# A change to a kernel

A Trainium2 kernel in raw Bass. Each change is traced through the code before it is run; then its result is given, and at the end why.

## The inputs

From the reference program:

~~~python
D_MODEL = 1024
BATCH = 1
SEQ = 512
DEPTH = 2
ROPE_THETA = 10000.0
QBLOCK = 128
NORM_EPS = 1e-6
NEG_INF = -1e30
MLA_HEADS = 8
MLA_Q_LORA = 384
MLA_KV_LORA = 256
MLA_NOPE = 64
MLA_ROPE = 32
MLA_V = 64
SWA_HEADS = 8
SWA_KV_HEADS = 2
SWA_HD = 64
SWA_WINDOW = 128
DIFF_HEADS = 4
DIFF_HD = 64
FOX_HEADS = 8
FOX_HD = 64
FORGET_BIAS_MEAN = 3.0
EVEN_WIDTH = MLA_HEADS * MLA_V + SWA_HEADS * SWA_HD
ODD_WIDTH = DIFF_HEADS * 2 * DIFF_HD + FOX_HEADS * FOX_HD
EVEN_SPLITS = [MLA_Q_LORA, MLA_KV_LORA, MLA_ROPE, SWA_HEADS * SWA_HD,
               SWA_KV_HEADS * SWA_HD, SWA_KV_HEADS * SWA_HD, EVEN_WIDTH]
ODD_SPLITS = [DIFF_HEADS * 2 * DIFF_HD, DIFF_HEADS * 2 * DIFF_HD, DIFF_HEADS * 2 * DIFF_HD,
              FOX_HEADS * FOX_HD, FOX_HEADS * FOX_HD, FOX_HEADS * FOX_HD, FOX_HEADS, ODD_WIDTH]
EVEN_IN = sum(EVEN_SPLITS)
ODD_IN = sum(ODD_SPLITS)
DEPTH_2 = 1
HEAD_DIM = D_MODEL // 16
NSA_HEADS = 6
NSA_KV_GROUPS = 2
CMP_BLOCK = 32
CMP_STRIDE = 16
def setup_inputs(seed=0):
    out = dict(first_inputs(seed))
    for name, value in second_inputs(seed + 1).items():
        if name != "x":
            out[name + "_2"] = value
    return out
def setup_inputs(seed=0):
    import zlib
    import numpy as np
    out = dict(_drawn_inputs(seed))
    spreads = {}
    factors = {'b_ada': 2.783,
     'g_pre': 4.689,
     'g_post': 5.957,
     'ev_q_norm': 8.0,
     'ev_kv_norm': 8.0,
     'ev_sinks': 8.0,
     'od_subln': 8.0,
     'cmp_pos_2': 8.0,
     'w_ck1_2': 4.346,
     'w_ck2_2': 4.326,
     'hg_norm_w_2': 5.814,
     'rel_bias_2': 4.435}
    for name, (base, spread) in spreads.items():
        noise = np.random.default_rng([zlib.crc32(name.encode()), seed]).standard_normal(out[name].shape)
        drawn = base * np.exp(spread * noise) if base else spread * noise
        out[name] = jnp.asarray(drawn.astype(out[name].dtype))
    for name, factor in factors.items():
        out[name] = (out[name] * factor).astype(out[name].dtype)
    return out
~~~

## The kernel

This version passes the check below. Parts that the changes do not touch are left out, as marked.

~~~python
from contextlib import ExitStack
import math
import numpy as np
import concourse.bass as bass
from concourse import mybir
F32 = mybir.dt.float32
ALU = mybir.AluOpType
ACT = mybir.ActivationFunctionType
AX = mybir.AxisListType
P = 128
D = 1024
S = 512
T = S // P
# ... lines 14 to 17 left out
MN = 64
# ... lines 19 to 23 left out
CB, CS = 32, 16
NC = (S - CB) // CS + 1
# ... lines 26 to 29 left out
CLAMP = 80.0
NLEV = 7
HB = 64
HP = 3
GW = NLEV * HB
ADA = 3 * D
def bucket_onehots():
    dist = np.arange(-511, 513)
    n = np.maximum(dist, 0)
    large = 16 + (np.log(np.maximum(n, 1).astype(np.float32) / np.float32(16))
                  / np.float32(math.log(128 / 16)) * np.float32(16)).astype(np.int32)
    b = np.where(n < 16, n, np.clip(large, 0, 31))
    b = np.where(dist < 0, 32, b)
    fwd = (np.arange(33)[:, None] == b[None, :]).astype(np.float32)
    return np.ascontiguousarray(fwd[:, 1022:382:-1])
def constants():
    c = {}
    for name, dim in (("head", 64), ("lat", RD)):
        inv = 1.0 / (np.float32(10000.0) ** (np.arange(0, dim, 2, dtype=np.float32) / np.float32(dim)))
        ang = np.arange(S, dtype=np.float32)[:, None] * inv[None, :].astype(np.float32)
        cos, sin = np.cos(ang).astype(np.float32), np.sin(ang).astype(np.float32)
        c[f"cos_{name}"] = np.concatenate([cos, cos], 1)
        c[f"sin_{name}"] = np.concatenate([-sin, sin], 1)
    q, k = np.arange(P)[:, None], np.arange(P)[None, :]
    zero = np.zeros((P, S - P), np.float32)
    c["causal"] = np.concatenate([zero, np.where(k <= q, 0, NEG).astype(np.float32)], 1)
    c["strict"] = np.concatenate([zero, np.where(k < q, 0, NEG).astype(np.float32)], 1)
    c["window"] = np.concatenate([np.where(k > q, 0, NEG), np.where(k <= q, 0, NEG)], 1).astype(np.float32)
    c["ident"] = np.eye(P, dtype=np.float32)
    lev = []
    s, t = np.arange(P)[:, None] % HB, np.arange(HB)[None, :]
    for l in range(NLEV - 1):
        h = 1 << l
        lev.append((s // (2 * h) == t // (2 * h)) & (s % (2 * h) < h) & (t % (2 * h) >= h))
    lev.append(s == t)
    c["levels"] = np.concatenate(lev, 1).astype(np.float32)
    end = np.arange(NC) * CS + CB - 1
    ok = (np.arange(S)[:, None] >= end[None, :]).astype(np.float32)
    c["cmp_ok"] = ok
    c["onehot_r"] = bucket_onehots()
    return c
def finish_tile(L, i):
# ... lines 72 to 88 stand in the diff
     (("w", "fk"), [("fk", m) for m in range(4)]),
     (("w", "fv"), [("fv", i) for i in range(T)]),
     (("w", "gate1", 1), [("gate1", 1, i) for i in range(T)]),
     (("wo", 1, 0), []),
     (("wo", 1, 1), finish_tile(1, 0) + finish_tile(1, 1) + finish_tile(1, 2) + next_input(2, 0))],
    [(("w", "nz"), [("nz", i) for i in range(1, T)]),
     (("w", "sbqk"), [("sbq", 0), ("sbq", 1), ("sbk", 0), ("sbk", 1)]),
     (("w", "sbvz"), [("sbvz", i) for i in range(T)]),
     (("w", "hf"), [("hf", m) for m in range(3)]),
     (("w", "hz"), [("hz", i) for i in range(T)]),
# ... lines 99 to 108 stand in the diff
    names = [t for _, tiles in FILLERS[L] for t in tiles]
    counts, done = [], []
    for n, steps in SPREAD[L]:
        mine, names = names[:n], names[n:]
        ends, total = [], 0
        for t in mine:
            total += UNITS.get(t[0], KT)
            ends.append((total, t))
        at = 0
        for k in range(1, steps + 1):
            upto = total * k // steps
            counts.append(upto - at)
            done.append([t for e, t in ends if at < e <= upto])
            at = upto
    assert not names
    return counts, done
# ... lines 125 to 131 stand in the diff
    def transposes(name):
        jobs.extend((name, i) for i in range(T))
    def last_tile(L):
        jobs.extend(finish_tile(L, T - 1))
        chunk_end[("wo", L, 0)] = chunk_end[("wo", L, 1)] = len(jobs)
        for i in LEFT[L]:
            jobs.extend(next_input(L + 1, i))
    def fillers(L):
        for name, tiles in FILLERS[L]:
            chunk(name, tiles)
    jobs.append(("cols",))
    for c in range(4):
        if c == 3:
            jobs.extend(("hT", 0, k) for k in range(HT_FIRST))
        chunk(("ada", 0, c), [("adas", 0, c)])
        jobs.append(("adac", 0, c))
    jobs.extend(("hT", 0, k) for k in range(HT_FIRST, KT))
    chunk(("w", "cq"), [("cq", i) for i in range(T)])
    chunk(("w", "ckv"), [("ckv", i) for i in range(T)])
    jobs.append(("relrow", 0))
    jobs.append(("relrow", 1))
    transposes("cqT")
    transposes("ckvT")
    for w, t in (("uq", "mqT"), ("ukv", "mkT")):
        u = []
        for i in range(T + 1):
            if i < T:
                u += [(w, i, 0), (w, i, 1)]
            if i >= 1:
                u += [(t, i - 1, 0), (t, i - 1, 1)]
        chunk(("w", w), u)
    def with_transposes(a, b, ahead=()):
        u = []
        for i in range(T):
            if i == T - 1:
                u.extend(ahead)
            u.append((a, i))
            if i >= 1:
                u.append((b, i - 1))
        return u + [(b, T - 1)]
    chunk(("w", "sq"), with_transposes("sq", "sqT"))
    chunk(("w", "skv"), with_transposes("skv", "skT"))
    jobs.append(("gate0", 0, 0))
    fillers(0)
    last_tile(0)
    chunk(("w", "dq"), with_transposes("dq", "dqT", next_input(1, T - 1)))
    chunk(("w", "dk"), with_transposes("dk", "dkT"))
    chunk(("w", "dv"), [("dv", i) for i in range(T)])
    jobs.extend([("gate1", 0, 0), ("gate1", 0, 1)])
    fillers(1)
    last_tile(1)
    chunk(("w", "kvc"), [("vs", i) for i in range(T - 1)] + next_input(2, T - 1)
          + [("kc",), ("vc",), ("ks",), ("vs", T - 1)])
    chunk(("w", "kw"), [("kw",)] + [("vwg", i) for i in range(T)])
    chunk(("w", "nq"), [("nq", m) for m in range(3)])
    chunk(("w", "ck1"), [("ckh",)])
    chunk(("w", "cv1"), [("cvh",)])
    jobs.extend([("kcT",), ("vcT", 0), ("vcT", 1), ("nz", 0)])
    fillers(2)
    chunks.extend([("wo", 2, 0), ("wo", 2, 1)])
    for c in range(T + 1):
        if c < T - 1:
            jobs.append(("kbT", c))
        if c:
            jobs.extend([("mT", 2, c - 1, 0), ("mT", 2, c - 1, 1), ("y", 2, c - 1, 0), ("y", 2, c - 1, 1)])
        if c < T - 1:
            jobs.append(("st", c))
    chunk_end[("wo", 2, 0)] = chunk_end[("wo", 2, 1)] = len(jobs)
    return jobs, chunks, chunk_end
def attention_plan(L):
    groups = []
    if L == 0:
        for i in range(T):
            groups += [(kind, i, [[(kind, h, i)] for h in range(NH)]) for kind in ("mla", "swa")]
    elif L == 1:
        groups += [("dif", i, [[("dif", 2 * h, i), ("dif", 2 * h + 1, i)] for h in range(DH)]) for i in range(T)]
        groups += [("fox", i, [[("fox", h, i)] for h in range(NH)]) for i in range(T)]
    else:
        for i in range(T):
            groups += [(kind, i, [[(kind, h, i)] for h in range(NSH)]) for kind in ("cmp", "sel", "win")]
        groups += [("sb", i, [[("sb", h, i)] for h in range(SBH)]) for i in range(T)]
# ... lines 213 to 218 stand in the diff
HG_EARLY = (78, 84)
LOOK = 2
_CONSTS = ["cos_head", "sin_head", "cos_lat", "sin_lat", "causal", "strict", "window", "ident",
           "levels", "cmp_ok", "onehot_r"]
def two_block_kernel(nc, A, C, out):
    jobs, chunks, chunk_end = pr_plan()
    prn = {name: n for n, name in enumerate(jobs)}
    beside = {t for L in range(3) for _, tiles in FILLERS[L] for t in tiles}
    beside |= {("gate0", 0, 0), ("gate1", 0, 0), ("gate1", 0, 1), ("nz", 0)}
    bank_of, nth, per_bank, turn = [], [], [0] * 8, [0, 0]
    for name in jobs:
        few = name in beside or name[0] in ("kbT", "st") or name[:2] in (("mT", 2), ("y", 2))
        b = turn[few] % (2 if few else 8)
        turn[few] += 1
        per_bank[b] += 1
        bank_of.append(b)
        nth.append(per_bank[b])
    with ExitStack() as ctx:
        def sb(name, shape):
            return ctx.enter_context(nc.sbuf_tensor(name, shape, F32))
        def bank(name):
            return ctx.enter_context(nc.psum_tensor(name, [P, 512], F32))
        def sem(name):
            return ctx.enter_context(nc.semaphore(name))
        PR = [bank(f"PR{i}") for i in range(2)]
        SCB = ctx.enter_context(nc.psum_tensor("SC", [P, 1024], F32))
        PTB = ctx.enter_context(nc.psum_tensor("PT", [P, 1024], F32))
        SC = [SCB[:, 0:512], SCB[:, 512:1024]]
        PT = [PTB[:, 0:512], PTB[:, 512:1024]]
        GB = [v[:, :].rearrange("p (r n) -> p r n", r=2) for v in (SCB, PTB)]
        OB = [bank(f"OB{i}") for i in range(2)]
        JB = PR + SC + PT + OB
        ring = sb("ring", [P, RING, WCOLS])
        x = sb("x", [P, T, D])
        hT = sb("hT", [P, KT, S])
        tok = sb("tok", [P, T, D])
        stage = sb("stage", [P, 3072])
        pts = sb("pts", [P, 2, 512])
        t1 = sb("t1", [P, 512])
        t2 = sb("t2", [P, 512])
        d1 = sb("d1", [P, 512])
# ... lines 260 to 287 left out
        lamr = sb("lamr", [P, 4, 64])
        lam = sb("lam", [P, 8])
        subln = sb("subln", [P, 2 * MN])
        rsum = sb("rsum", [P, 16, NH])
        nmax = sb("nmax", [P, 16, NH])
        esink = sb("esink", [P, 16, NH])
        fbias = sb("fbias", [NH, 1])
        fr = sb("fr", [P, 16])
        lam_ss = sb("lam_ss", [P, T])
        arena = sb("arena", [P, 17984])
        def carve(sizes):
            at, got = 0, {}
            for name, shape, rows in sizes:
                n = int(np.prod(shape))
                v = arena[0:rows, at:at + n]
                if len(shape) == 2:
                    v = v.rearrange("p (a b) -> p a b", a=shape[0])
                if len(shape) == 3:
                    v = v.rearrange("p (a b c) -> p a b c", a=shape[0], b=shape[1])
                got[name] = v
                at += n
            assert at <= 17600, at
            return got
        a0 = carve([("mqT", (NH, S), MQ), ("mkT", (NH, S), MQ), ("mV", (T, NH * MN), P),
                    ("sqT", (4, S), P), ("skT", (S,), P), ("sV", (T, P), P), ("krr", (T, RD), P),
                    ("cqT", (3, S), P), ("ckvT", (2, S), P)])
        a1 = carve([("dqT", (DH, S), P), ("dkT", (DH, S), P), ("dV", (T, 512), P),
                    ("fqT", (NH, S), MN + 2), ("fkT", (NH, S), MN + 2), ("fV", (T, 512), P)])
        a2 = carve([("nqT", (3, S), P), ("ksT", (S,), P), ("kwT", (S,), P), ("vs", (T, P), P),
                    ("vw", (T, P), P), ("B", (NSH, S), P), ("sbq", (2, S), P), ("sbk", (2, S), P),
                    ("sbv", (T, 256), P), ("hgt", (T * NSH * NC,), P), ("hq", (3, S), P),
                    ("key", (3, S), P), ("b", (3, S), P), ("hi", (T, 384), P),
                    ("gates", (T, 18), P), ("kcT", (NC,), P), ("vc", (NG, MN), NC),
                    ("cmpok", (T, NC), P), ("hk", (NG * NC,), P), ("hv", (NG * NC,), P),
                    ("ck2", (MN,), P), ("cv2", (MN,), P)])
        kvC = {n: arena[:, o:o + 1024].rearrange("p (g t) -> p g t", g=NG)
               for n, o in (("k", 6656), ("v", 7680))}
        relrow = arena[0:NSH, 16384:17024]
        onehot_r = arena[0:33, 17024:17664]
        tbl = arena[0:33, 17664:17664 + NSH]
        blk = {"k": stage[:, 0:992].rearrange("p (c n) -> p c n", c=16),
# ... lines 329 to 335 stand in the diff
        att = [att_all[:, 256 * n:256 * n + 256].rearrange("p (r t) -> p r t", r=2) for n in range(2)]
        ybuf2 = spare[:, 0:2048].rearrange("p (b n) -> p b n", b=2)
        kbT = arena[:, 6144:6528]
        dec = [arena[:, 6528 + 4 * r:6531 + 4 * r] for r in range(2)]
        state = arena[:, 6656:7040].rearrange("p (m e) -> p m e", m=3)
        hgnorm = arena[:, 17600:17984]
        gm = stage[:, 0:2 * GW].rearrange("p (r n) -> p r n", r=2)
        levels = grow[:, 0:GW]
        lng = arena[:, 7680:8704]
        lnb = arena[:, 8704:9728]
        cqn = stage[:, 0:1536].rearrange("p (i n) -> p i n", i=T)
        ckvn = stage[:, 1536:2560].rearrange("p (i n) -> p i n", i=T)
        qtok = stage[:, 0:1536].rearrange("p (b n) -> p b n", b=2)
        ktok = stage[:, 1536:3072].rearrange("p (b n) -> p b n", b=2)
        rtok = stage[:, 0:1024].rearrange("p (b n) -> p b n", b=2)
        rktok = stage[:, 1024:1280].rearrange("p (b n) -> p b n", b=2)
        bgate = arena[:, 13440:14464]
        gpost = arena[:, 14464:15488]
        strip_sums = [arena[:, 15488:16000], arena[:, 17408:17920]]
        grows = [arena[:, 16384:17408], grow]
        zm = stage[:, 0:1024].rearrange("p (b n) -> p b n", b=2)
        pb = stage[:, 1024:3072].rearrange("p (b n) -> p b n", b=NP)
        frow = arena[0:NH, 16384:16896]
        nfrow = arena[0:NH, 16896:17408]
        pr_done = sem("pr_done")
        pr_free = [sem(f"pr_free{i}") for i in range(8)]
        w_in = [sem(f"w_in{i}") for i in range(RING)]
        v_in = sem("v_in")
        x_in = sem("x_in")
        c_in = sem("c_in")
        oh_in = sem("oh_in")
        row_in = sem("row_in")
        l1_in = sem("l1_in")
        l2_in = sem("l2_in")
        hg_in = sem("hg_in")
        ln_in = sem("ln_in")
        frow_in = sem("frow_in")
        rel_out = sem("rel_out")
        rep_out = sem("rep_out")
        rel_in = sem("rel_in")
        y_out = sem("y_out")
        act_seq = sem("act_seq")
# ... lines 378 to 429 left out
        for L in range(3):
            for g, (kind, i, vus) in enumerate(plan[L]):
                for j, sus in enumerate(vus):
                    v_no[L, g, j] = len(v_units)
                    for su in sus:
                        s_no[su] = len(s_units)
                        s_units.append((L, g, su, len(v_units)))
                    v_units.append((L, g, j, sus))
# ... lines 438 to 440 left out
        for v, e in enumerate(v_units):
            if e[3][0][0] in ("dif", "cmp"):
                post_no[v] = len(post_no)
        def steps(L):
            mine = [v for v, e in enumerate(v_units) if e[0] == L]
            s_all = [s for s, e in enumerate(s_units) if e[0] == L]
# ... lines 447 to 496 left out
        def take(eng, name):
            p = prn[name]
            eng.wait_ge(pr_done, p + 1)
# ... lines 500 to 509 left out
                eng.wait_ge(pr_free[b], nth[last])
        def freed(eng, name):
            p = prn[name]
            eng.wait_ge(pr_free[bank_of[p]], nth[p])
        def used(eng, name):
            eng.wait_ge(pr_done, prn[name] + 1)
        OFF1 = {n: o for n, o in zip(("dq", "dk", "dv", "fq", "fk", "fv", "ff", "gate"),
                                     (0, 512, 1024, 1536, 2048, 2560, 3072, 3080))}
        def wsrc(w, c0, n):
            return w[:, c0:c0 + n].rearrange("(k p) n -> p k n", p=P)
        def chunk_parts(name):
            kind = name[0]
            if kind == "ada":
                return KT, 512, [(slice(0, 512), wsrc(A["w_ada"][name[1]], 512 * name[2], 512))]
            if kind == "wo":
                w = {0: A["ev_w_out"][0], 1: A["od_w_out"][0], 2: A["w_out_2"][0]}[name[1]]
                return KT, 512, [(slice(0, 512), wsrc(w, 512 * name[2], 512))]
            n = name[1]
            ev, od, w2 = A["ev_w_in"][0], A["od_w_in"][0], A["w_in_2"][0]
            if n in ("uq", "ukv"):
                w = A["ev_w_uq"][0] if n == "uq" else A["ev_w_ukv"][0]
                return w.shape[0] // P, w.shape[1], [(slice(0, w.shape[1]), wsrc(w, 0, w.shape[1]))]
            if n in ("ck1", "cv1"):
                w = A["w_ck1_2" if n == "ck1" else "w_cv1_2"][0]
                return 16, P, [(slice(0, P), wsrc(w, 0, P))]
            if n == "nq":
                w = w2[:, 0:384].rearrange("(k p) (g m d) -> m p k g d", p=P, g=NG, m=3)
                return KT, 384, [((m, g), w[m][:, :, g, :]) for m in range(3) for g in range(NG)]
            at = {"cq": (ev, 0, 384), "ckv": (ev, 384, 288), "sq": (ev, 672, 512), "skv": (ev, 1184, 256),
                  "kvc": (w2, 384, 512), "kw": (w2, 896, 274), "nz": (w2, 1170, 384),
                  "sbqk": (w2, 1554, 512), "sbvz": (w2, 2066, 512), "hq": (w2, 2578, 384),
                  "hf": (w2, 2962, 384), "hi": (w2, 3346, 384), "hz": (w2, 3730, 384)}
            if n in at:
                w, c0, n_ = at[n]
            elif n == "gate0":
                w, c0, n_ = ev, 1440 + 512 * name[2], 512
            elif n == "gate1":
                w, c0, n_ = od, OFF1["gate"] + 512 * name[2], 512
            else:
                w, c0, n_ = od, OFF1[n], 8 if n == "ff" else 512
            return KT, n_, [(slice(0, n_), wsrc(w, c0, n_))]
        schedule = [filler_schedule(L) for L in range(3)]
# ... lines 552 to 564 stand in the diff
        scr = nc.dram_tensor("rel_rows", [NSH, P, 640], F32, kind="Internal").ap()
        block = ctx.enter_context(nc.Block())
# ... lines 567 to 574 stand in the diff
                    sp.dma_start(gpost, rows(A["g_post"], D)).then_inc(row_in, 16)
                    drained(sp, ("relrow", 1))
                    sp.dma_start(one, relrow).then_inc(rel_out, 16)
                if c == ("ada", 0, 5):
                    sp.wait_ge(rel_out, 16)
                    sp.dma_start(scr, bass.AP(one.tensor, one.offset, [[640, NSH], [0, P], [1, 640]])).then_inc(rep_out, 16)
                if c == ("ada", 1, 4):
                    drained(sp, ("adag", 0, 1))
                    sp.dma_start(bgate, rows(A["b_ada"], D, ADA + 2 * D)).then_inc(row_in, 16)
                    sp.dma_start(gpost, rows(A["g_post"], D, D)).then_inc(row_in, 16)
                for where, src in chunk_parts(c)[2]:
                    if isinstance(where, tuple):
# ... lines 587 to 593 stand in the diff
                    sp.dma_start(a2["B"], bass.AP(scr.tensor, scr.offset + P - 1,
                                                  [[639, P], [640 * P, NSH], [1, S]])).then_inc(rel_in, 16)
            for i in range(T):
                sp.wait_ge(x_s, 2 * T + i + 1)
                sp.dma_start(out[0, i * P:i * P + P, :], x[:, i, :]).then_inc(y_out, 16)
            sp.wait_ge(y_out, 16 * T)
        @block.tensor
        def _(pe):
            count = [0]
            def begin(name):
                p = prn[name]
                assert p == count[0], (name, p, count[0])
                count[0] += 1
                if nth[p] > 1:
# ... lines 608 to 614 stand in the diff
                    mm = pe.matmul(dst, lhs(k), rhs(k), start=(k == 0), stop=(k == K - 1))
                return mm
            def token_major(name, W, i, c0, n, src=hT, K=KT):
                b = begin(name)
                contract(b[:, 0:n], lambda k: src[:, k, i * P:i * P + P], lambda k: W[:, k, c0:c0 + n],
                         K).then_inc(pr_done, 1)
            def feature_major(name, W, c0, m=P):
                b = begin(name)
                contract(b[0:m, :], lambda k: W[:, k, c0:c0 + m], lambda k: hT[:, k, :], KT).then_inc(pr_done, 1)
            def transposes(name, srcs, m=P):
                b = begin(name)
                for j, s in enumerate(srcs):
                    tr = pe.transpose(b[0:m, j * P:j * P + P], s, ident[:, :])
                tr.then_inc(pr_done, 1)
            FEATURE = {"fq": P, "fk": P, "ff": NH, "sbq": P, "sbk": P, "hf": P, "hq": P}
            WIDTH = {"nz": 384, "hi": 384, "hz": 384}
            def ready_input(L, i):
                if L == 2:
                    pe.wait_ge(x_s, T + i + 1)
                else:
                    pe.wait_ge(xn_s, T + i + 1)
            def mixed_ready(L, i):
                for g in range(2):
                    freed(pe, ("mT", L, i, g))
            def input_ready(L, i):
                for g in range(2):
                    freed(pe, ("hT", L, i, g))
            def tile_matmuls(name):
                kind = name[0]
                if kind in ("mT", "hT"):
                    L, i, g = name[1:]
                    if kind == "mT" and g == 0:
                        pe.wait_ge(ob_free, g_no[L, 2 * i + 1 if L == 0 else T + i] + 1)
                    if kind == "hT":
                        ready_input(L, i)
                    rows_ = x if name[:2] == ("hT", 2) else tok
                    transposes(name, [rows_[:, i, (4 * g + j) * P:(4 * g + j + 1) * P] for j in range(4)])
                    yield
                    return
                if kind == "y":
                    L, i, h = name[1:]
                    mixed_ready(L, i)
                W = None if kind in ("adac", "adag") else weights(("wo", L, h) if kind == "y" else chunk_of[name])
                b = begin(name)
                if kind == "adac":
                    freed(pe, ("adas", *name[1:]))
                    sums = strip_sums[STRIP_CHUNKS.index(name[1:]) % 2]
                    for m in range(4):
                        mm = pe.matmul(b[:, m:m + 1], sums[:, m * P:m * P + P], pick[:, :], start=True, stop=True)
                    mm.then_inc(pr_done, 1)
                    yield
                    return
                if kind == "adag":
                    freed(pe, ("adas", name[1], name[2] + 4))
                    sums = strip_sums[STRIP_CHUNKS.index((name[1], name[2] + 4)) % 2]
                    pe.matmul(b[:, :], pick[:, :].to_broadcast([P, P]), sums, start=True,
                              stop=True).then_inc(pr_done, 1)
                    yield
                    return
                if kind == "adas":
                    w = P // STRIPS
                    for k in range(KT):
# ... lines 677 to 679 left out
                        if k == KT - 1:
                            mm.then_inc(pr_done, 1)
# ... lines 682 to 684 left out
                for k in range(KT):
# ... lines 686 to 694 left out
                    if k == KT - 1:
                        mm.then_inc(pr_done, 1)
# ... lines 697 to 707 left out
            def attention(L):
                def values(v):
# ... lines 710 to 718 left out
                    for n, vb in enumerate(blocks):
# ... lines 720 to 729 left out
                for r, (v, (_, g, j, sus), new) in enumerate(steps(L)):
# ... lines 731 to 762 left out
            def output_tile(i):
                for g in range(2):
                    b = begin(("mT", 2, i, g))
                    for j in range(4):
# ... lines 767 to 770 left out
                        if j == 3:
                            tr.then_inc(pr_done, 1)
                        yield
                drained(pe, ("mT", 2, i, 1))
                for h in range(2):
                    W = weights(("wo", 2, h))
                    b = begin(("y", 2, i, h))
                    for k in range(KT):
                        mm = pe.matmul(b[:, :], hT[:, k, i * P:i * P + P], W[:, k, :], start=(k == 0), stop=(k == KT - 1))
                        if k == KT - 1:
                            mm.then_inc(pr_done, 1)
                        yield
            def last_tile(L):
# ... lines 784 to 787 left out
                for name in finish_tile(L, T - 1):
                    whole_tile(name)
                for i in LEFT[L]:
                    for name in next_input(L + 1, i):
# ... lines 792 to 794 left out
            pe.transpose(b[:, 0:77], vrows[:, :], ident[0:77, 0:77]).then_inc(pr_done, 1)
            pe.wait_ge(pool_seq, 1)
            pe.wait_ge(cond_s, 1)
            for c in range(4):
                if c == 3:
                    make_hT(upto=HT_FIRST)
                W = weights(("ada", 0, c))
                b = begin(("adas", 0, c))
# ... lines 803 to 807 left out
                mm.then_inc(pr_done, 1)
                freed(pe, ("adas", 0, c))
                b = begin(("adac", 0, c))
# ... lines 811 to 813 left out
                mm.then_inc(pr_done, 1)
# ... lines 815 to 823 left out
            for r in range(2):
                b = begin(("relrow", r))
                pe.matmul(b[0:NSH, 0:320], tbl, onehot_r[:, 320 * r:320 * r + 320],
                          start=True, stop=True).then_inc(pr_done, 1)
# ... lines 828 to 834 left out
            for w, src, K, n, tr_name, tile in (("uq", a0["cqT"], 3, 384, "mqT", qtok),
                                                ("ukv", a0["ckvT"], 2, 512, "mkT", ktok)):
                W = weights(("w", w))
                for i in range(T + 1):
                    if i < T:
                        for g in range(2):
                            token_major((w, i, g), W, i, n * g, n, src, K)
# ... lines 842 to 846 left out
            def roped(name, n, nt, tile):
                W = weights(("w", name[0]))
                for i in range(T + 1):
                    if name[0] == "dq" and i < T:
                        if i == T - 1:
                            for job in next_input(1, i):
# ... lines 853 to 861 left out
            whole_tile(("gate0", 0, 0))
            banks_back(pe, ("gate0", 0, 0))
# ... lines 864 to 879 left out
            for job in next_input(2, T - 1):
                whole_tile(job)
            input_ready(2, T - 1)
            for n, name in enumerate((("kc",), ("vc",), ("ks",))):
# ... lines 884 to 893 left out
            for n, name in (("k", "ckh"), ("v", "cvh")):
# ... lines 895 to 897 left out
                contract(b[:, 0:NG * NC], lambda k: W[:, k, :], lambda k: blk[n][:, k, :], 16).then_inc(pr_done, 1)
            drained(pe, ("cvh",))
            b = begin(("kcT",))
            pe.matmul(b[0:MN, 0:NG * NC], a2["ck2"], a2["hk"], start=True, stop=True).then_inc(pr_done, 1)
            for g in range(NG):
                b = begin(("vcT", g))
                pe.matmul(b[0:NC, 0:MN], a2["hv"][:, g * NC:g * NC + NC], a2["cv2"],
                          start=True, stop=True).then_inc(pr_done, 1)
# ... lines 906 to 909 left out
            drained(pe, ("hi", T - 1))
# ... lines 911 to 914 left out
            for c in range(T):
# ... lines 916 to 939 left out
                def outputs(m):
# ... lines 941 to 950 left out
                    for r in range(2):
                        h = 2 * m + r
                        mm = pe.matmul(OB[c % 2][:, h * MN:h * MN + MN], att[n % 2][:, r, :],
                                       a2["hi"][:, c, h * MN:h * MN + MN],
# ... lines 955 to 972 left out
                if c < T - 1:
                    drained(pe, ("kbT", c))
                    b = begin(("st", c))
                    for m in range(3):
                        mm = pe.matmul(b[:, m * P:m * P + P], kbT[:, m * P:m * P + P],
                                       a2["hi"][:, c, m * P:m * P + P], start=True, stop=True)
                    mm.then_inc(pr_done, 1)
# ... lines 980 to 982 left out
        def _(act):
# ... lines 984 to 998 left out
            def copy(dst, src, scale=1.0):
                return act.activation(dst, src, ACT.Copy, scale=scale)
# ... lines 1001 to 1009 left out
            def exp_neg(name, n):
                t = (t1, t2)[len(gates_seen) % 2][:, 0:n]
                gates_seen.append(name)
# ... lines 1013 to 1053 left out
            def tile_done(name):
                kind = name[0]
                if kind in ("gate0", "gate1"):
# ... lines 1057 to 1081 left out
                elif kind == "hf":
                    chains.append(forget_tile(name[1]))
# ... lines 1084 to 1089 left out
                elif kind == "y":
                    chains.append(residual_chain(*name[1:3]))
# ... lines 1092 to 1104 left out
            def attention(L):
# ... lines 1106 to 1112 left out
                for r_, (v, (_, g, j, sus), new) in enumerate(steps(L)):
                    for s in new:
# ... lines 1115 to 1123 left out
                        if su[0] == "sb":
# ... lines 1125 to 1129 left out
                            pending.append(s)
                            continue
# ... lines 1132 to 1154 left out
                    if L == 2 and r_ in HG_EARLY:
                        exponentials(HG_EARLY.index(r_))
# ... lines 1157 to 1189 left out
            for src in (A["c"], A["b_ada"][0:1, 0:2 * D], A["b_ada"][1:2, 0:2 * D], A["g_pre"],
                        A["ev_q_norm"], A["ev_kv_norm"], A["cmp_pos_2"][0]):
                n = int(np.prod(src.shape)) // P
                act.dma_start(vrows[at:at + n, :], bass.AP(src.tensor, src.offset, [[P, n], [1, P]])).then_inc(v_in, 16)
# ... lines 1194 to 1243 left out
            tile_done(("gate0", 0, 0))
# ... lines 1245 to 1318 left out
        def _(pool):
# ... lines 1320 to 1328 left out
            drained(pool, ("adag", 1, 1))
# ... lines 1330 to 1370 left out
            nsa = [g for g, e in enumerate(plan[2]) if e[0] != "sb"][-1]
# ... lines 1372 to 1377 left out
            used(pool, ("hi", T - 1))
# ... lines 1379 to 1388 left out
        def _(dve):
# ... lines 1390 to 1412 left out
            def rsqrt(src, n, width, eps):
                say(ts(rv[:, 0:n], src, 1.0 / width, ALU.mult, eps, ALU.add), rs_v, "rs_v")
# ... lines 1415 to 1481 left out
            def modulation(L, c):
                b = take(dve, ("adac", L, c))
                if c == 0 and L:
                    drained(dve, ("hT", L - 1, KT - 1))
                release(tt(modc[:, 4 * c:4 * c + 4], b[:, 0:4], bcol[:, L, 4 * c:4 * c + 4], ALU.add),
                        ("adac", L, c))
# ... lines 1488 to 1494 left out
            def rope(dst, src, nh, w, cos, sin):
# ... lines 1496 to 1498 left out
                link(tt(a, src, spread(cos, nh), ALU.mult))
                link(tt(b[:, :, 0:h], src[:, :, h:w], spread(sin[:, 0:h], nh), ALU.mult))
                link(tt(b[:, :, h:w], src[:, :, 0:h], spread(sin[:, h:w], nh), ALU.mult))
                return a, b
            def norm_tile(name, i, width, dst):
                b = take(dve, name)
                hear(sq_s, "sq_s")
                rsqrt(ss[:, 0:1], 1, width, EPS)
                return b, ts(dst, b[:, 0:width], rr[:, 0:1], ALU.mult)
# ... lines 1508 to 1510 left out
            def sigmoid(name, c0, n):
                b = take(dve, name)
                t = (t1, t2)[len(gates_seen) % 2]
                gates_seen.append(name)
                say(ts(t[:, 0:n], b[:, c0:c0 + n], -SIG_CLAMP, ALU.max), sil_c, "sil_c")
                return b, t
            def silu(name, c0, n, dst):
                b, t = sigmoid(name, c0, n)
                late.append((name, dst, b[:, c0:c0 + n], t[:, 0:n]))
            def finish_gates():
                for name, dst, z, t in late:
                    hear(sil_s, "sil_s")
                    release(tt(dst, z, t, ALU.mult), name)
                late.clear()
            def tile_done(name):
                kind, i = name[0], name[-1]
                if kind in ("gate0", "gate1"):
                    silu(name, 0, 512, tok[:, i, 512 * name[1]:512 * name[1] + 512])
                elif kind == "adac":
                    modulation(name[1], name[2])
                elif kind == "adas":
                    b = take(dve, name)
                    release(dve.tensor_copy(strip_sums[STRIP_CHUNKS.index(name[1:]) % 2], b[:, :]), name)
                elif kind == "adag":
# ... lines 1535 to 1564 left out
                elif kind == "hi":
                    b = take(dve, name)
                    release(dve.tensor_copy(a2["hi"][:, i, :], b[:, 0:384]), name)
                elif kind == "hz":
                    silu(name, 0, 384, tok[:, i, 640:1024])
                elif kind == "hf":
                    chains.append(forget_tile(i))
# ... lines 1572 to 1576 left out
                elif kind == "y" and i == 1:
                    result_half(*name[1:3])
                    chains.append(residual_chain(*name[1:3]))
# ... lines 1580 to 1603 left out
            def finish_group(L, g, part=0):
# ... lines 1605 to 1618 left out
                elif kind == "dif" and part == 0:
# ... lines 1620 to 1626 left out
                    late_group.append((L, g))
# ... lines 1628 to 1637 left out
                else:
                    br = ("cmp", "sel", "win").index(kind)
                    link(dve.reciprocal(fr[:, 0:NSH], rsum[:, row, 0:NSH]))
                    gate = a2["gates"][:, i, br:18:3]
                    link(tt(fr[:, 0:NSH], fr[:, 0:NSH], gate, ALU.mult))
# ... lines 1643 to 1654 left out
            def attention(L):
# ... lines 1656 to 1658 left out
                        s = pending.pop()
                        n = score_operands(s_units[s][2])[4]
                        z, l = zm[:, s % 2, 0:n], (t1, t2)[s % 2][:, 0:n]
                        hear(sb_l, "sb_l")
                        link(stt(d1[:, 0:n], z, 0.0, l, ALU.max, ALU.add))
                        link(dve.tensor_tensor_scan(d2[:, 0:n][:, ::-1], d1[:, 0:n][:, ::-1],
                                                    d1[:, 0:n][:, ::-1], 0.0, ALU.add, ALU.bypass))
                        say(stt(z, d2[:, 0:n], -1.0, z, ALU.mult, ALU.add), sb_a, "sb_a")
                for r_, (v, (_, g, j, sus), new) in enumerate(steps(L)):
                    for s in new:
                        _, sg, su, _ = s_units[s]
                        _, _, mask, scale, n = score_operands(su)
                        row, c = g_no[L, sg] % 16, su[1]
                        if su[0] != "sb":
                            stick_tail()
                        dve.wait_ge(s_done, s + 1)
                        if s >= 2:
                            dve.wait_ge(p_done, s - 1)
                        z = zm[:, s % 2, 0:n]
                        if su[0] == "sb":
                            give(tt(z, SC[s % 2][:, 0:n], mask, ALU.add), masked, s + 1)
                            stick_tail()
                            pending.append(s)
                            continue
                        start = sink[:, 1, c:c + 1] if su[0] == "swa" else 3.0e38
                        give(dve.tensor_tensor_reduce(out=z, in0=SC[s % 2][:, 0:n], in1=mask, scale=-scale,
                                                      scalar=start, op0=ALU.add, op1=ALU.min,
                                                      accum_out=nmax[:, row, c:c + 1]), masked, s + 1)
                    if s_units[-1][0] == L and s_no[sus[-1]] + LOOK >= len(s_units) - 1:
                        stick_tail()
                    s = s_no[sus[-1]]
                    n = score_operands(sus[-1])[4]
                    row = g_no[L, g] % 16
                    if sus[-1][0] == "dif":
                        c = sus[0][1]
                        dve.wait_ge(p_done, s + 1)
                        link(dve.reciprocal(fr[:, 8:9], rsum[:, row, c + 1:c + 2]))
                        link(stt(fr[:, 8:9], fr[:, 8:9], rsum[:, row, c:c + 1], lam[:, 5:6], ALU.mult, ALU.mult))
                        give(stt(pb[:, s % NP, 0:n], pb[:, s % NP, 0:n], fr[:, 8:9], pb[:, (s - 1) % NP, 0:n],
                                 ALU.mult, ALU.add), post, post_no[v] + 1)
                    if sus[-1][0] == "cmp":
# ... lines 1700 to 1712 stand in the diff
                finish_group(L, len(plan[L]) - 1)
            def last_tile(L):
                i = T - 1
                yb = tok[:, i, :]
                mixed_half(L, i)
                for chain in chains:
                    for _ in chain:
                        pass
                result_half(L, i)
                for n in LEFT[L]:
                    input_half(L + 1, n)
                hear(sq_s, "sq_s")
                rsqrt(ss[:, 0:1], 1, D, EPS)
                link(stt(yb, yb, rr[:, 0:1], grows[L][:, :], ALU.mult, ALU.mult))
                say(tt(x[:, i, :], x[:, i, :], yb, ALU.add), x_s, "x_s")
                if L == 0:
                    square_sum(i)
                    normalise_tile(i)
            b = take(dve, ("cols",))
            release(dve.tensor_copy(cols[:, :], b[:, 0:77]), ("cols",))
            say(ts(cond[:, :], cT[:, :], -CLAMP, ALU.max), exp_b, "exp_b")
            hear(exp_c, "exp_c")
            link(ts(cond[:, :], cond[:, :], 1.0, ALU.add))
            link(dve.reciprocal(cond[:, :], cond[:, :]))
            say(tt(cond[:, :], cT[:, :], cond[:, :], ALU.mult), cond_s, "cond_s")
            link(dve.tensor_reduce(pick[:, :], ident[:, ::P // STRIPS], AX.X, ALU.add))
            def first_sums(c):
                b = take(dve, ("adas", 0, c))
                release(dve.tensor_copy((d1, d2)[c % 2][:, :], b[:, :]), ("adas", 0, c))
            first_sums(0)
            dve.wait_ge(x_in, 16)
            square_sum(0)
            square_sum(1)
            first_sums(1)
            modulation(0, 0)
            square_sum(2)
            square_sum(3)
            first_sums(2)
            modulation(0, 1)
            normalise(0)
            modulation(0, 2)
# ... lines 1754 to 1812 left out
            tile_done(("gate0", 0, 0))
            finish_gates()
# ... lines 1815 to 1831 left out
            finish_gates()
            tile_done(("gate1", 0, 1))
            finish_gates()
# ... lines 1835 to 1838 left out
            def blocks(n):
                for g in range(NG):
                    src = kvC[n][:, g, 0:S]
                    src = bass.AP(src.tensor, src.offset, [list(src.ap[0]), [2, 16], [CS, NC]])
                    ins = tt(blk[n][:, :, g * NC:g * NC + NC], src, widen(pos2, NC), ALU.add)
# ... lines 1844 to 1873 left out
            finish_gates()
# ... lines 1875 to 1877 left out
            used(dve, ("hi", T - 1))
# ... lines 1879 to 1896 left out
            for c in range(T):
# ... lines 1898 to 1930 left out
                if c < T - 1:
                    b = take(dve, ("st", c))
                    for m in range(3):
                        for r in range(2):
                            q = slice(MN * r, MN * r + MN)
                            src = b[q, m * P + MN * r:m * P + MN * r + MN]
                            dst = state[q, m, MN * r:MN * r + MN]
                            if c == 0:
                                ins = dve.tensor_copy(dst, src)
                            else:
                                ins = stt(dst, dst, dec[c % 2][q, m:m + 1], src,
# ... lines 1942 to 1989 left out
~~~

## The check

Each version is built for the chip and then run in the instruction-level simulator with its race detector on. The run must end, and the outputs must be finite and agree with the reference within bounds. A version can fail by a data race, a semaphore race, a deadlock, NaN or inf, wrong values, a read of memory that it has not written, or a refusal by the build. The simulator fills memory that was never written with NaN and refuses most reads of bytes that still belong to an earlier tile. The race detector takes semaphore waits and drains, with what follows from them, as order. Queue order serves between TensorE's matmuls and transposes, except in the row-tile case below; on another engine it does not order a compute instruction's write after an earlier compute instruction's read, whatever the distance. It also counts as data races, when nothing orders them, two engines on one PSUM bank and 32-partition quadrant, reads included; two matmuls from different row tiles of one tiling mode into one bank and quadrant; and two Pool instructions in which different Q7 cores both read or both write the same 16 partitions, the cores being counted from each operand's start partition. A wait on an engine's compute instruction covers its earlier compute instructions. Most reads of SBUF or PSUM bytes last written under another tensor's name are refused, padding included.

## Change 1, to the kernel above

~~~diff
--- before.py
+++ after.py
@@ -72,17 +72,20 @@
     return [("mT", L, i, 0), ("mT", L, i, 1), ("y", L, i, 0), ("y", L, i, 1)]
 def next_input(L, i):
     return [("hT", L, i, 0), ("hT", L, i, 1)]
+def strip_sum(chunk_):
+    return ("adag", chunk_[0], chunk_[1] - 4) if chunk_[1] >= 4 else ("adac", *chunk_)
+STRIP_CHUNKS = [(0, 4), (1, 0), (0, 5), (1, 1), (1, 2), (1, 4), (1, 3), (1, 5)]
+GATES = [("gate0", 1, 0), ("gate0", 0, 1), ("gate0", 1, 1), ("gate0", 0, 2), ("gate0", 1, 2), ("gate0", 0, 3),
+         ("gate0", 1, 3)]
 FILLERS = [
-    [(("w", "gate0", 0), [("gate0", 0, i) for i in range(1, T)]),
-     (("w", "gate0", 1), [("gate0", 1, i) for i in range(T)])]
-    + [(("ada", 0, 4), [("adas", 0, 4)]), (("ada", 1, 0), [("adas", 1, 0), ("adag", 0, 0)]),
-       (("ada", 0, 5), [("adas", 0, 5), ("adac", 1, 0)]), (("ada", 1, 1), [("adas", 1, 1), ("adag", 0, 1)]),
-       (("ada", 1, 2), [("adas", 1, 2), ("adac", 1, 1)]), (("ada", 1, 4), [("adas", 1, 4), ("adac", 1, 2)]),
-       (("ada", 1, 3), [("adas", 1, 3), ("adag", 1, 0)]),
-       (("ada", 1, 5), [("adas", 1, 5), ("adac", 1, 3), ("adag", 1, 1)]),
+    [(("w", "gate0", 0), []), (("w", "gate0", 1), [])]
+    + [(("ada", *STRIP_CHUNKS[0]), [("adas", *STRIP_CHUNKS[0])])]
+    + [part for now, then, gate in zip(STRIP_CHUNKS, STRIP_CHUNKS[1:], GATES) for part in
+       ((("w",) + gate[:-1], [gate]), (("ada", *then), [("adas", *then)]), (("ada", *now), [strip_sum(now)]))]
+    + [
        (("wo", 0, 0), []),
-       (("wo", 0, 1), finish_tile(0, 0) + finish_tile(0, 1) + next_input(1, 0) + finish_tile(0, 2)
-        + next_input(1, 1))],
+       (("wo", 0, 1), finish_tile(0, 0)[:3] + [strip_sum((1, 5))] + finish_tile(0, 0)[3:] + finish_tile(0, 1)
+        + next_input(1, 0) + finish_tile(0, 2) + next_input(1, 1))],
     [(("w", "gate1", 0), [("gate1", 0, i) for i in range(2, T)]),
      (("w", "ff"), [("ff",)]),
      (("w", "fq"), [("fq", m) for m in range(4)]),
@@ -99,10 +102,9 @@
      (("w", "hq"), [("hq", m) for m in range(3)]),
      (("w", "hi"), [("hi", i) for i in range(T)])],
 ]
-STRIP_CHUNKS = [(0, 4), (1, 0), (0, 5), (1, 1), (1, 2), (1, 4), (1, 3), (1, 5)]
 HT_FIRST = 4
 STRIPS = 4
-SPREAD = [[(7, 20), (16, 14), (4, 8), (4, 8), (6, 8), (2, 6)], [(15, 15), (4, 12), (4, 8), (4, 7), (6, 6)], [(21, 68), (4, 14)]]
+SPREAD = [[(4, 5)] + [(3, 4)] * 6 + [(5, 9), (6, 11), (4, 10), (2, 5)], [(15, 15), (4, 12), (4, 8), (4, 7), (6, 6)], [(21, 68), (4, 14)]]
 LEFT = [(2,), (1, 2)]
 UNITS = {"adac": 1, "adas": 2, "adag": 1, "mT": 1, "hT": 1}
 def filler_schedule(L):
@@ -125,7 +127,8 @@
 def pr_plan():
     jobs, chunks = [], []
     def chunk(name, names):
-        chunks.append(name)
+        if name not in chunks:
+            chunks.append(name)
         jobs.extend(names)
         chunk_end[name] = len(jobs)
     chunk_end = {}
@@ -213,6 +216,21 @@
     return groups
 OUT_SPREAD = [8, 4, 4, 8]
 RING = 3
+def ring_slots(chunks):
+    slots, turn, kept = {}, 0, {}
+    for c in chunks:
+        if c[0] == "ada" and c[1:] in STRIP_CHUNKS:
+            slots[c] = kept["ada"]
+            continue
+        if c[0] == "wo" and c[1] == 0:
+            slots[c] = kept["gate", c[2]]
+            continue
+        slots[c] = turn % RING
+        turn += 1
+        if c[:2] == ("w", "gate0"):
+            kept["gate", c[2]] = slots[c]
+            kept["ada"] = turn % RING
+    return slots
 WCOLS = KT * 512
 SIG_CLAMP = 44.0
 NP = 4
@@ -329,7 +347,8 @@
                "v": stage[:, 1024:1024 + 992].rearrange("p (c n) -> p c n", c=16)}
         Y = [arena[:, o:o + NLEV * 384].rearrange("p (l m t) -> p l m t", l=NLEV, m=3)
              for o in (0, 2688)]
-        spare = ring[:, chunks.index(("w", "hi")) % RING, :]
+        slot = ring_slots(chunks)
+        spare = ring[:, slot["w", "hi"], :]
         qb = [v.rearrange("p (m t) -> p m t", m=3) for v in (arena[:, 5376:5760], spare[:, 2048:2432])]
         kb = [v.rearrange("p (m t) -> p m t", m=3) for v in (arena[:, 5760:6144], spare[:, 2432:2816])]
         att_all = spare[:, 2816:3328]
@@ -552,13 +571,13 @@
         chunk_of = {t: c for L in range(3) for c, tiles in FILLERS[L] for t in tiles}
         for name in (("gate0", 0, 0), ("gate1", 0, 0), ("gate1", 0, 1), ("nz", 0)):
             chunk_of[name] = ("w",) + name[:-1]
-        chunk_no = {c: n for n, c in enumerate(chunks)}
         w_val, w_view, filled = {}, {}, [0] * RING
         for n, c in enumerate(chunks):
             K, width, parts = chunk_parts(c)
-            filled[n % RING] += 16 * len(parts)
-            w_val[c] = filled[n % RING]
-            w_view[c] = ring[:, n % RING, 0:K * width].rearrange("p (k n) -> p k n", k=K)
+            r = slot[c]
+            filled[r] += 16 * len(parts)
+            w_val[c] = filled[r]
+            w_view[c] = ring[:, r, 0:K * width].rearrange("p (k n) -> p k n", k=K)
         def rows(ap, n, at=0):
             return bass.AP(ap.tensor, ap.offset + at, [[0, P], [1, n]])
         one = nc.dram_tensor("rel_row", [NSH, 640], F32, kind="Internal").ap()
@@ -567,8 +586,9 @@
         @block.sync
         def _(sp):
             for n, c in enumerate(chunks):
-                if n >= RING:
-                    sp.wait_ge(pr_done, chunk_end[chunks[n - RING]])
+                earlier = [o for o in chunks[:n] if slot[o] == slot[c]]
+                if earlier:
+                    sp.wait_ge(pr_done, chunk_end[earlier[-1]])
                 if c == ("w", "gate0", 0):
                     used(sp, ("ukv", T - 1, 1))
                     sp.dma_start(bgate, rows(A["b_ada"], D, 2 * D)).then_inc(row_in, 16)
@@ -587,7 +607,7 @@
                         dst = w_view[c][:, :, where[0] * P + where[1] * MN:where[0] * P + where[1] * MN + MN]
                     else:
                         dst = w_view[c][:, :, where]
-                    sp.dma_start(dst, src).then_inc(w_in[n % RING], 16)
+                    sp.dma_start(dst, src).then_inc(w_in[slot[c]], 16)
                 if c == ("w", "kw"):
                     sp.wait_ge(rep_out, 16)
                     sp.wait_ge(ob_free, g_no[1, len(plan[1]) - 1] + 1)
@@ -608,7 +628,7 @@
                     pe.wait_ge(pr_free[bank_of[p]], nth[p] - 1)
                 return JB[bank_of[p]]
             def weights(c):
-                pe.wait_ge(w_in[chunk_no[c] % RING], w_val[c])
+                pe.wait_ge(w_in[slot[c]], w_val[c])
                 return w_view[c]
             def contract(dst, lhs, rhs, K):
                 for k in range(K):
@@ -1700,13 +1720,13 @@
                         dve.wait_ge(p_done, s + 1)
                         give(tt(pb[:, s % NP, 0:n], pb[:, s % NP, 0:n], a2["cmpok"][:, plan[L][g][1], 0:n], ALU.mult),
                              post, post_no[v] + 1)
+                    finish_gates()
                     if late_group:
                         finish_group(*late_group.pop(), part=1)
                     if v >= 1 and v_units[v - 1][0] == L and last_v[L, v_units[v - 1][1]] == v - 1:
                         finish_group(L, v_units[v - 1][1])
                     for chain in chains:
                         next(chain, None)
-                    finish_gates()
                     if r_ < len(schedule[L][1]):
                         for name in schedule[L][1][r_]:
                             tile_done(name)
~~~

### Trace

1. The diff, hunk by hunk.
   - `strip_sum`, `STRIP_CHUNKS` and `GATES` are defined early. `FILLERS[0]` interleaves gate tiles, strip matmuls (`adas`) and strip sums (`adag`/`adac`), naming one chunk in several entries.
   - The old `STRIP_CHUNKS` line goes. `SPREAD[0]` is respread.
   - `chunk` appends a name once but sets `chunk_end[name]` on every call.
   - `ring_slots` assigns ring slots: one slot for all late `ada` chunks, and the gate slots for `("wo", 0, h)`.
   - `spare`, `w_val`, `w_view`, the fill semaphores `w_in`, the SP wait on `pr_done` and PE's `weights` use `slot`.
   - VectorE's `finish_gates()` moves before the group finishing in the attention step.

2. Counts against `SPREAD[0]`. `zip(STRIP_CHUNKS, STRIP_CHUNKS[1:], GATES)` runs min(8, 7, 7) = 7 trips of three tiles, so 21. The leading `adas(0,4)` makes 22. The output list holds 3 + 1 + 1 + 4 + 2 + 4 + 2 = 17, total 39. `SPREAD[0]` takes 4 + 6·3 + 5 + 6 + 4 + 2 = 39, so `assert not names` holds. Steps: 5 + 24 + 9 + 11 + 10 + 5 = 64, and layer 0 has 4 tiles × 2 kinds × 8 heads = 64 units. The counts close.

3. Job numbers up to the fillers, from `pr_plan`.
   - `cols` is job 0. Three `ada` pairs reach 7 jobs, four `hT` reach 11, the fourth pair 13, four more `hT` 17 (`hT` has KT = 8).
   - `cq` 21, `ckv` 25, two `relrow` 27, `cqT` 31, `ckvT` 35, `uq`/`mqT` 51, `ukv`/`mkT` 67, `sq` 75, `skv` 83, `gate0,0,0` 84.
   - The fillers begin: `adas(0,4)` is job 84, `gate0,1,0` job 85, `adas(1,0)` job 86, `adag(0,0)` job 87. The next trip gives `gate0,0,1` 88, `adas(0,5)` 89, `adac(1,0)` 90.

4. Slots from `ring_slots`. Ten chunks precede the gates: `ada` 0..3 (whose `c[1:]` is not in `STRIP_CHUNKS`), `cq`, `ckv`, `uq`, `ukv`, `sq`, `skv`. So `("w","gate0",0)` has turn 10, slot 1; `("w","gate0",1)` has turn 11, slot 2. The second gate chunk leaves `kept["ada"] = turn % RING` = 12 % 3 = 0. All eight late `ada` chunks therefore sit in slot 0, one after another, the first following `skv` (turn 9, slot 0).

5. Chunk order. With `if name not in chunks`, the list after the gates is `ada` (0,4), (1,0), (0,5), (1,1), (1,2), (1,4), (1,3), (1,5), then `wo` 0,0 and 0,1. SP walks this order in one stream.

6. `chunk_end` of the shared names. For `("ada",0,4)` the first call sets the end after job 84, so 85. The first zip trip ends with `(("ada", *now), [strip_sum(now)])`, now = (0,4), and `chunk_end[name] = len(jobs)` runs again after job 87: the value becomes 88. Question: does a later user of slot 0 have to load before job 87 can finish?

7. The SP side. For c = `("ada",1,0)`, `earlier = [o for o in chunks[:n] if slot[o] == slot[c]]` ends in `("ada",0,4)`, so the line `sp.wait_ge(pr_done, chunk_end[earlier[-1]])` asks for `pr_done >= 88`. Only after it does SP issue `sp.dma_start(dst, src).then_inc(w_in[slot[c]], 16)` for this chunk.

8. The PE side. Job 86, `adas(1,0)`, takes `W = weights(... chunk_of[name])`, and `chunk_of[("adas",1,0)]` is `("ada",1,0)`. `weights` executes `pe.wait_ge(w_in[slot[c]], w_val[c])`, slot 0, with a `w_val` that counts this chunk's own 16 beyond `("ada",0,4)`'s. No other DMA raises `w_in[0]` in between: the next slot-0 chunk, (0,5), stands later in SP's order. PE blocks until chunk (1,0) has landed.

9. Can `pr_done` reach 88 otherwise? Each job adds 1, on its last PE instruction, and `begin` asserts `p == count[0]`, so jobs are issued in list order. When PE blocks at job 86, jobs 0..85 have been issued and `pr_done` can reach only 86. Job 87, `adag(0,0)`, comes after 86 on the same engine. The Trainium skill states that MATMULs start and complete in program order; only LDWEIGHTS is pulled ahead, and nothing there lets a later matmul pass a blocked earlier one. So SP needs 88, PE stops at 86, and each waits for the other.

10. Is there a way out? Job 87 does not read the ring: the `adag` branch has `W = None` and reads `sums`, so the ring slot itself is free after job 84. The wait still uses the overwritten value 88. The pair is not in two slots either: step 4 gives slot 0 to both. A middle trip has the same shape: `("ada",1,1)` waits for the end of `("ada",0,5)`, which follows `adas(1,1)`. The cycle does not depend on timing.

11. The same question for the gates. `("w","gate0",0)` finally ends after `gate0,0,3`, and `("w","gate0",1)` after `gate0,1,3`. Their slots are next taken by `wo` 0,0 and 0,1, whose first tile `y,0,0,0` comes after all gates. No cycle there.

12. Strip buffers. `strip_sums` alternates by index in `STRIP_CHUNKS`. `adas(0,5)` (job 89) reuses buffer 0, last read by `adag(0,0)` (job 87). VectorE's copy follows `take`, a wait on `pr_done` of 90, so the read is finished. `adag(1,1)` moves behind `y,0,0,0`; no strip chunk follows (1,5), so its buffer 1 is not overwritten before it by another strip. This closes.

13. The moved `finish_gates()`. It drains `late`, with `hear(sil_s)`, then `tt(dst, z, t)`; entries come from `tile_done` of the preceding trip in either place. ScalarE's matching lines are left out, so the effect on its order against VectorE is not decided here. It does not touch the SP/PE cycle.

14. Weighing. Steps 2 and 12 close, step 13 stays open, and the cycle of steps 6 to 9 holds on every schedule: SP waits for job 87, which follows job 86, which waits for the load SP is holding back. It is met at the first late strip after (0,4), early in layer 0 attention, before any output. The forecast is a deadlock.

Verdict before the run: it deadlocks (chance of passing: 3 in 100).

### Result

The version deadlocked.

~~~text
DeadlockException: Deadlock detected!
simulate(): machine quiescent with 6 timeline(s) still parked — deadlock:
  Core 0: SP waits for PE, PE waits for SP.
  Core 0: SP is stuck at I-88 (DMACopy, kernel.py:610): pr_done (Sem100) is 86 and must be >= 88. PE I-861 (Matmult, kernel.py:698) would add 1, but comes 10 instructions after I-850, where PE is stuck; 177 more instructions would add to it.
  Core 0: PE is stuck at I-850 (EventSemaphore, just before kernel.py:698): w_in0 (Sem109) is 80 and must be >= 96. SP I-88 (DMACopy, kernel.py:610) would add 16, but SP is stuck at it; 15 more instructions would add to it.
  Core 0: PL is stuck at I-7669 (EventSemaphore, just before kernel.py:1350): pv_done (Sem163) is 3 and must be >= 64. PE I-866 (Matmult, kernel.py:741) would add 1, but comes 13 instructions after I-850, where PE is stuck; 196 more instructions would add to it.
  Core 0: ACT is stuck at I-5132 (EventSemaphore, just before kernel.py:1020): pt_done (Sem160) is 4 and must be >= 5. PE I-857 (Matmult, kernel.py:775) would add 1, but comes 6 instructions after I-850, where PE is stuck; 195 more instructions would add to it.
  Core 0: DVE is stuck at I-8452 (TensorCopy, kernel.py:1553): pr_done (Sem100) is 86 and must be >= 87. PE I-861 (Matmult, kernel.py:698) would add 1, but comes 10 instructions after I-850, where PE is stuck; 177 more instructions would add to it.
~~~

## Trying a fix

Steps 6 to 9 found it. SP I-88 is their slot-0 load: pr_done is 86 and must be 88; PE I-850 holds w_in0 at 80, below 96. The entry `(("ada", *now), [strip_sum(now)])` set it off; each sum must belong to the chunk just used.

~~~diff
--- before.py
+++ after.py
@@ -82,5 +82,5 @@
     + [(("ada", *STRIP_CHUNKS[0]), [("adas", *STRIP_CHUNKS[0])])]
     + [part for now, then, gate in zip(STRIP_CHUNKS, STRIP_CHUNKS[1:], GATES) for part in
-       ((("w",) + gate[:-1], [gate]), (("ada", *then), [("adas", *then)]), (("ada", *now), [strip_sum(now)]))]
+       ((("w",) + gate[:-1], [gate]), (("ada", *then), [("adas", *then), strip_sum(now)]))]
     + [
        (("wo", 0, 0), []),
~~~

Job order, the 39 tiles and the 64 steps stay. `chunk_end` becomes 85 for (0,4) and 88 for (1,0), whose slot is next needed by job 89, so every late strip load can start before PE needs it. The gate and `wo` slots already close. The open risk is the two-bank rotation: a sum takes its gate's bank two jobs later and so leans on the moved `finish_gates()`, whose ScalarE partner is left out. A second deadlock is possible but less likely. Chance of passing: 80 in 100.

The patched version passed the check.

The pass confirms that filing each sum with the strip chunk read just before it cures the fault; the patched version was not run on a chip. The cause's "PE I-850 holds w_in0 at 80" is wrong: PE waits there, and SP's loads raise the count. The cause's "each sum must belong to the chunk just used" is too strict: any chunk already in the list whose slot is next needed only after the sum would serve. From (1,0) on, a late strip's release count still covers one job after its last read, since the sum reads `strip_sums`; nothing of the change is given up. The forecast's bank risk brought no failure.

## Why change 1 failed

A ring slot's release count may cover neither the first job that needs the slot's next load nor any job behind it. The rule comes from `chunk_end[name] = len(jobs)`, which counts a chunk's last entry even when its tile reads no weights, together with PE's fixed job order.

The old kernel ran the same overwrite line. There each filler chunk was named once, and a load waited on the chunk three places earlier.

The cycle consists of ordinary semaphore waits, and the Trainium skill's page on debugging hangs names unsatisfiable waits as a cause of hangs, so a chip would hang too (not run).

The trace in hindsight. The forecast was right, and steps 6 to 9 decided it. The slot assignment of step 4 and the chunk's own 16 of step 8 agree with the message. Step 13 left the moved `finish_gates()` open because ScalarE's lines are left out; the patched version keeps that move and passed, so it brought no failure there. The gate and strip-buffer checks of steps 11 and 12 hold in the printed code.

To carry over. When a change lets one weight chunk be named by several job entries, recompute its release count from its last entry, and check that no job before that count needs the next load into the same ring slot.
